# A change to a kernel

A Trainium2 kernel in raw Bass. Each change is traced through the code before it is run; then its result is given, and at the end why.

## The inputs

From the reference program:

~~~python
D_MODEL = 1024
BATCH = 1
SEQ = 256
DEPTH = 2
HEAD_DIM = 64
MOBA_HEADS = D_MODEL // (2 * HEAD_DIM)
MOBA_BLOCK = 256
MOBA_TOPK = 3
NSA_HEADS = D_MODEL // (2 * HEAD_DIM)
NSA_KV_GROUPS = 2
NSA_HEADS_PER_GROUP = NSA_HEADS // NSA_KV_GROUPS
NSA_CMP_BLOCK = 32
NSA_CMP_STRIDE = 16
NSA_CMP_HIDDEN = 256
NSA_SLC_BLOCK = 64
NSA_TOPN = 16
NSA_WINDOW = 512
NSA_FORCE_SCORE = 1e6
FOX_HEADS = D_MODEL // HEAD_DIM
D_FF = 4 * D_MODEL
REL_BUCKETS = 32
REL_MAX_DISTANCE = 1024
QUERY_BLOCK = 128
SEQ_ALIGN = MOBA_BLOCK
RMS_EPS = 1e-5
NEG_INF = -1e30
MOBA_W = MOBA_HEADS * HEAD_DIM
NSA_W = NSA_HEADS * HEAD_DIM
NSA_KV_W = NSA_KV_GROUPS * HEAD_DIM
EVEN_SPLITS = (MOBA_W, MOBA_W, MOBA_W, NSA_W) + (NSA_KV_W,) * 6 + (3 * NSA_HEADS,)
EVEN_IN = sum(EVEN_SPLITS)
FOX_W = FOX_HEADS * HEAD_DIM
ODD_SPLITS = (FOX_W, FOX_W, FOX_W, FOX_HEADS)
ODD_IN = sum(ODD_SPLITS)
N_BIAS_HEADS = MOBA_HEADS + NSA_HEADS
DEPTH_2 = 1
ATTN_HEADS = 8
ATTN_QK_DIM = 32
Q_BLOCK = 128
def setup_inputs(seed=0):
    out = dict(first_inputs(seed))
    for name, value in second_inputs(seed + 1).items():
        if name != "x":
            out[name + "_2"] = value
    return out
def setup_inputs(seed=0):
    import zlib
    import numpy as np
    out = dict(_drawn_inputs(seed))
    spreads = {}
    factors = {'mix_norm': 3.726,
     'cmp_pos_k': 7.781,
     'lambda_q1_2': 8.0,
     'lambda_k1_2': 8.0,
     'lambda_q2_2': 3.782,
     'lambda_k2_2': 34.928,
     'attn_subln_g_2': 2.985,
     'conv_b_2': 3.722,
     'ffn2_post_g_2': 3.587}
    for name, (base, spread) in spreads.items():
        noise = np.random.default_rng([zlib.crc32(name.encode()), seed]).standard_normal(out[name].shape)
        drawn = base * np.exp(spread * noise) if base else spread * noise
        out[name] = __import__('jax').numpy.asarray(drawn.astype(out[name].dtype))
    for name, factor in factors.items():
        out[name] = (out[name] * factor).astype(out[name].dtype)
    return out
~~~

## The kernel

This version passes the check below. Parts that the changes do not touch are left out, as marked.

~~~python
from contextlib import ExitStack
from itertools import groupby
import numpy as np
import concourse.bass as bass
from concourse import mybir
F32 = mybir.dt.float32
F32R = mybir.dt.float32r
BF16 = mybir.dt.bfloat16
ALU = mybir.AluOpType
ACT = mybir.ActivationFunctionType
AX = mybir.AxisListType.X
NEG = -1e30
D = 1024
KT = 8
T = 256
# ... lines 16 to 23 left out
def plan():
# ... lines 25 to 65 left out
    def ffn(p):
# ... lines 67 to 72 left out
        if p == "ffn1":
# ... lines 74 to 77 left out
    ffn("ffn1")
# ... lines 79 to 168 left out
MISC = 7
# ... lines 170 to 173 left out
    def wait_ge(self, sem, value):
        if self.met.get(sem.name, 0) < value:
            self.met[sem.name] = value
            self.g.wait_ge(sem, value)
# ... lines 178 to 180 left out
    def link(self, ins):
        ins.then_inc(self.step, 1)
        self.n += 1
    def settle(self):
        if self.n:
            self.wait_ge(self.step, self.n)
class Gemm:
    def __init__(self, name, kind, nt, nk, per, drain, kmajor=0, after=2, fixed=(), wide=False, ring=None):
        self.name, self.kind, self.nt, self.nk, self.per = name, kind, nt, nk, per
        self.drain, self.kmajor, self.after, self.fixed = drain, kmajor, after, fixed
        self.blocks, self.events = [], []
        self.bank, self.free, self.end, self.out, self.lows = {}, {}, {}, {}, {}
        self.lowered = name in ("up0", "up1", "gate1", "gate2", "ffn1")
# ... lines 194 to 231 left out
def gemms():
    return [
# ... lines 234 to 255 left out
        Gemm("gate1", "cols", 2 * F2, 8, 16, "ev_dve", wide=True), Gemm("ffn1", "cols", 8, F2, 11, "pg", wide=True, ring=4),
# ... lines 257 to 264 left out
        Gemm("mo", "cols", 8, 12, 16, "pg", kmajor=4, fixed=(3, 4, 0, 1, 2)),
# ... lines 266 to 272 left out
    for G in products:
# ... lines 274 to 299 left out
        for i, (n, k, c, at) in enumerate(G.order):
            left_chunk[c], left_pair[pair(n)] = i, i
        seen = set()
        G.first = chunk
        for i, (n, k, c, at) in enumerate(G.order):
# ... lines 305 to 318 left out
        at = G.events.index(early[-1])
        late = G.events[at + 1:]
        G.events = [x for x in G.events[:at] if x not in early]
# ... lines 322 to 325 left out
def stream_no(c, at=0):
    return 1 + at // 4 if c == 0 else 5 + at // 8 if c == 1 else 5 + c
SEMS = ("fsum dga dgp iw smv er ct0 ct1 gated iv ptd rl eps psa psb pss pr ysq ysum acc adt ah al blk blkh blkl bt0 bt1 const cq cts cum cva cvd cz d_c d_out d_scr d_v ea "
        "ev_act ev_dve rel low ex fah fal gemm gp gq gs gz h_down0 h_down1 h_eo h_oo hi lam_a lam_d lf lo mh ml mx na "
        "d_g warm warmed y0 acc0 split d_row ht_a ht_p z0 z1 s0 s1 pre fl fy fr o_v o_p fo nb_a nb_m nb_y nrm oa oh ol om pa pce pcm pcs pct pcx pg pmm pn_v psq pt ptc pv py q0 q1 q2 q3 r ra "
        "ra2 row rq ry ry2 sbq sc sd smu sp_a sp_e sp_l sp_u spl sq sqr step_act step_dve step_pool sx sy "
        "csd table tp v0 v1 w0 w1 w2 wt x0 x1 x2 x3 xh xl y1 yd yn zero zs").split()
def build(nc, wstream, cdram, vdram, xdram, scratch, out):
# ... lines 334 to 337 left out
    with ctx:
        S = {n: ctx.enter_context(nc.semaphore("s_" + n)) for n in SEMS}
        products = gemms()
        G = {p.name: p for p in products}
# ... lines 342 to 349 left out
        def place(name, n, dt=F32, at=None):
            size = n * (2 if dt == BF16 else 4)
            if at is None:
                o = top[0]
                top[0] += (size + 31) // 32 * 32
                assert top[0] <= nc.sbuf_usable_end, (name, top[0])
            else:
                o = at[0]
                at[0] += (size + 31) // 32 * 32
                assert at[0] <= at[1], (name, at)
            return nc.alloc_sbuf_tensor_at(name, [128, n], dt, offset=o)
        RAW = [place(f"raw{i}", CH) for i in range(RAWN)]
        WH = [place(f"wh{i}", CH, F32R) for i in range(HLN)]
        WL = [place(f"wl{i}", CH, F32R) for i in range(HLN)]
        H = place("h", KT * T)
        x_at = top[0]
        XB = place("xb", 2 * KT * T, F32R)
        XH, XL = XB[:, 0:KT * T], XB[:, KT * T:2 * KT * T]
        ah_at = top[0]
        al_at = ah_at + 4 * FF * T
        AB = place("ab", 2 * FF * T, F32R)
        AH, AL = AB[:, 0:FF * T], AB[:, FF * T:2 * FF * T]
        c_at = top[0]
        C = place("consts", NCONST)
        o = c_at + 4 * CONST_AT["ndist"][0]
        trir = place("trir", 384, F32R, at=[o, o + 1536])
        V = place("vecs", NVEC)
        identb = place("identb", 128, BF16)
        maskqb = place("maskqb", 128, BF16)
        maskkb = place("maskkb", 128, BF16)
        ndistb = place("ndistb", 384, BF16)
        slopeb = place("slopeb", 1024, BF16)
        ACC = place("acc", T)
        SQ = place("sq", 2 * T)
        RB = place("rb", T + 2)
        RT = place("rt", 2 * (T + 2))
        RQ = place("rq", T)
# ... lines 387 to 393 stand in the diff
        ACC2 = place("acc2", T)
        RB2 = place("rb2", T)
        f_at = [top[0], top[0] + 7 * 1536]
        PB = [place(f"pb{i}", 384) for i in range(4)]
        PT = [place(f"pt{i}", 384) for i in range(3)]
        TF = [place(f"tf{i}", 512, at=f_at) for i in range(4)]
        SG = [place(f"sg{i}", T, at=f_at) for i in range(2)]
        TMP = [place(f"tmp{i}", 512) for i in range(2)]
        def mid():
            return [top[0], nc.sbuf_usable_end]
        def over(hi):
            return [ah_at + 1024 * hi, ah_at + 1024 * FF], [al_at + 1024 * hi, al_at + 1024 * FF]
        ra, rl, m = *over(KT), mid()
        e_qm, e_km, e_qn = (place(n, 4 * T, at=ra) for n in ("e_qm", "e_km", "e_qn"))
        e_ks = place("e_ks", 2 * T, at=ra)
        late = [ra[0], ra[0] + 16 * T]
        e_r = place("e_r", 4 * T, at=ra)
        e_bt = place("e_bt", 16 * 256, at=rl)
        e_v = [place(f"e_v{i}", 792, at=m) for i in range(2)]
        e_blkh = place("e_blkh", 2 * 480, F32R, at=rl)
        e_blkl = place("e_blkl", 2 * 480, F32R, at=rl)
        e_hz = place("e_hz", 256, at=late)
        e_hs = [place("e_hs", 256, at=late), SMALL[:, 256:512]]
        e_ht = place("e_ht", 2 * 30, at=ra)
        e_hr = place("e_hr", 2 * 256, at=ra)
        e_kc = place("e_kc", 32, at=ra)
        e_vc = place("e_vc", 128, at=ra)
        e_pc = place("e_pc", 512, at=late)
        e_ptc = [place(f"e_ptc{i}", 256, at=ra) for i in range(2)]
        ra, rl, m = *over(KT + 4), mid()
        o_q = place("o_q", 8 * T, at=ra)
        o_k = place("o_k", 8 * T, at=rl)
# ... lines 426 to 447 left out
        DT, ADT, NA = CQ[:, 0:32], CQ[:, 32:64], CQ[:, 64:96]
# ... lines 449 to 452 left out
        PS = [ctx.enter_context(nc.psum_tensor(f"ps{i}", [128, 512], F32)) for i in range(8)]
# ... lines 454 to 463 left out
        def rbx(n, t=RB):
# ... lines 465 to 530 left out
        def act_gemm(e, p, after=None, drain=None, ahead=2, first=None):
# ... lines 532 to 541 left out
        def dve_gemm(e, p, behind, after=None, drain=None, ahead=2, first=None, between=None, tight=0):
# ... lines 543 to 555 left out
        def pe_chunk(e, c, at=0):
            e.wait_ge(S["lo"], stream_no(c, at))
            return WH[c % HLN], WL[c % HLN]
        def pe_cols(e, p, ks, xb, ready, after=None, part=slice(None), high=None):
# ... lines 560 to 639 left out
        def pe_quad(e, p, ready, after=None):
# ... lines 641 to 665 left out
        def act_split(e, n, k):
# ... lines 667 to 669 left out
            e.g.activation(XH[:, tile(k)], H[:, tile(k)], ACT.Copy, scale=gain(n, k)).then_inc(S["xh"], 1)
        def act_square(e, n, k):
            for i in range(sums_of(n)):
# ... lines 673 to 678 left out
                kw = {"scale": v_("final", k, 1)} if i else {}
# ... lines 680 to 699 left out
        def pe_finish(n, free, toks=True):
            def f(e):
# ... lines 702 to 710 left out
                o = PS[MISC]
# ... lines 712 to 720 left out
        def rsqrt_act(e, a, o):
            e.link(e.g.activation(o, a, ACT.Ln))
            e.settle()
            return e.g.activation(o, o, ACT.Exp, scale=-0.5)
        def rsqrt_sums(e, w, eps, no):
            e.wait_ge(S["eps"], 1)
            e.g.activation(RB[:, 0:w], PS[MISC][:, 0:w], ACT.Ln,
                           bias=EPS[:, 0:1] if eps == 1e-5 else EPS[:, 1:2]).then_inc(S["rl"], 1)
            e.wait_ge(S["rl"], no)
            return e.g.activation(RB[:, 0:w], RB[:, 0:w], ACT.Exp, scale=-0.5)
        def ln_no(n):
            return n + 1 if n < 4 else n
        def rsqrt_dve(e, a, b, o, factor=1.0):
            e.link(e.g.tensor_tensor(b, o, o, ALU.mult))
            e.settle()
            e.link(e.g.scalar_tensor_tensor(out=b, in0=b, scalar=-0.5 * factor, in1=a, op0=ALU.mult, op1=ALU.mult))
            e.settle()
            return e.g.scalar_tensor_tensor(out=o, in0=b, scalar=1.5 * factor, in1=o, op0=ALU.add, op1=ALU.mult)
        def norm_width(n, toks):
            return T + 2 if toks else T
        def dve_finish(n, eps, toks=True, then=None):
            def f(e):
                w = norm_width(n, toks)
                a, b = RT[:, 0:w], RT[:, T + 2:T + 2 + w]
                e.wait_ge(S["rl"], ln_no(n))
                e.link(e.g.tensor_scalar(a, PS[MISC][:, 0:w], eps, None, ALU.add))
                e.wait_ge(S["ry"], n + 1)
                rsqrt_dve(e, a, b, RB[:, 0:w]).then_inc(S["r"], 1)
# ... lines 749 to 752 left out
        def act_finish(n, eps, toks=True):
            def f(e):
                w = norm_width(n, toks)
                e.wait_ge(S["nrm"], n + 1)
                rsqrt_sums(e, w, eps, ln_no(n)).then_inc(S["ry"], 1)
            return f
        def scaled(value):
            def then(e):
                e.g.tensor_scalar(RQ[:, :], RB[:, 0:T], value, None, ALU.mult).then_inc(S["rq"], 1)
            return then
        def rt(tb):
            return RB[:, T + tb:T + tb + 1]
        def dve_to(p, dst, n, by=None):
            def drain(e, u):
# ... lines 767 to 772 left out
                src, r = two(PS[p.bank[u]][:, :]), rbx(2, RQ if by else RB)
# ... lines 774 to 787 left out
        def act_toks(p, dst, lo, n):
            def drain(e, tb):
                e.wait_ge(*p.end[tb])
                e.wait_ge(S["r"], n + 1)
                e.g.activation(dst[tb][:, lo:lo + p.nt], PS[p.bank[tb]][:, 0:p.nt], ACT.Copy,
                               scale=rt(tb)).then_inc(S["ev_act"], 1)
            return drain
        def act_quad(p, dst, n, split):
            def drain(e, u):
# ... lines 797 to 805 left out
                e.g.activation(to, src, ACT.Copy, scale=rt(tb)).then_inc(S["ev_act"], 1)
            return drain
        def dve_quad(p, dst, n, bias):
            def drain(e, u):
                if u < 2:
                    e.wait_ge(*p.end[u])
                    e.wait_ge(S["r"], n + 1)
                    e.g.scalar_tensor_tensor(out=dst[:, u * 16:u * 16 + 16], in0=PS[p.bank[u]][:, 0:16], scalar=rt(u),
                                             in1=bias, op0=ALU.mult, op1=ALU.add).then_inc(S["split"], 1)
# ... lines 815 to 841 left out
        def act_exp_biased(e, A, i):
            p = PB[i % 4]
            e.wait_ge(S["mx"], A.base + i + 1)
            e.g.activation(p[:, 0:128], p[:, 0:128], ACT.Exp, scale=-1.0, bias=nm(i)[:, 0:1], accum_out=sm(i)[:, 0:1])
            e.g.activation(p[:, 128:384], p[:, 128:384], ACT.Exp, scale=-1.0, bias=nm(i)[:, 1:2],
# ... lines 847 to 878 left out
        def dve_reciprocal(e, A, q):
            e.wait_ge(S["ex"], A.base + q + 1)
            e.g.reciprocal(rs(q), sm(q)).then_inc(S["iv"], 1)
# ... lines 882 to 905 left out
        def act_begin(e):
# ... lines 907 to 909 left out
            e.g.dma_start(V[:, KT:NVEC], vdram[:, KT:NVEC]).then_inc(S["d_v"], 16)
            e.g.preload_act_table_set("natural_log_exp_and_others")
            e.split = 2
            for k in range(KT):
                if k % 2 == 0:
                    s = quarters[k // 2]
                    e.wait_ge(S[f"q{k // 2}"], 16)
                    e.g.activation(WH[0][:, s], RAW[0][:, s], ACT.Copy).then_inc(S["hi"], 1)
                    e.wait_ge(S[f"x{k // 2}"], 16)
                act_split(e, 0, k)
            for i, s in enumerate(halves):
                e.wait_ge(S[f"v{i}"], 16)
                e.g.activation(WH[1][:, s], RAW[1][:, s], ACT.Copy).then_inc(S["hi"], 1)
            for s in halves:
                e.g.activation(Y[:, s], H[:, s], ACT.Square).then_inc(S["y0"], 1)
        def dve_begin(e):
            e.g.memset(identb[:, :], 0.0).then_inc(S["warm"], 1)
            e.split = 2
            for k in range(KT):
                if k % 2 == 0:
                    s = quarters[k // 2]
                    e.wait_ge(S["hi"], k // 2 + 1)
                    e.g.tensor_tensor(WL[0][:, s], RAW[0][:, s], f32(WH[0][:, s]), ALU.subtract).then_inc(S["lo"], 1)
                dve_split(e, 0, k)
            for i, s in enumerate(halves):
                e.wait_ge(S["hi"], 5 + i)
                e.g.tensor_tensor(WL[1][:, s], RAW[1][:, s], f32(WH[1][:, s]), ALU.subtract).then_inc(S["lo"], 1)
            e.wait_ge(S["y0"], 2)
            e.link(e.g.tensor_tensor(Y[:, 0:1024], Y[:, 0:1024], Y[:, 1024:2048], ALU.add))
            e.settle()
            e.link(e.g.tensor_tensor(Y[:, 0:512], Y[:, 0:512], Y[:, 512:1024], ALU.add))
            e.settle()
# ... lines 942 to 949 stand in the diff
            e.wait_ge(S["warmed"], 1)
            for dst, name in ((identb, "ident"), (maskqb, "maskq"), (maskkb, "maskk"), (ndistb, "ndist")):
                e.g.tensor_copy(dst[:, :], c_(name))
            for h in range(8):
                ins = e.g.tensor_scalar(slopeb[:, h * 128:h * 128 + 128], c_("ident"), 2.0 ** -(h + 1), 0.0, ALU.mult,
                                        ALU.add)
            e.link(ins)
            e.settle()
            for x, name in ((0, "tri"), (1, "tri"), (2, "ones")):
                ins = e.g.tensor_copy(trir[:, x * 128:x * 128 + 128], c_(name))
            ins.then_inc(S["const"], 1)
            e.wait_ge(S["d_v"], 16)
            e.g.tensor_tensor(g12[:, :], v_("final"), v_("f1pre"), ALU.mult).then_inc(S["const"], 1)
        EVEN = Attention(0, 24, (3, 4, MISC, 2), (5, 6), 0)
        def spread_bias(e, half):
            e.wait_ge(S["d_scr"], 16)
            hs = slice(2048 * half, 2048 * half + 2048)
            for a in range(8):
                src = bass.AP(scratch.tensor, 8 * half * 16 * 385 + 127 - 16 * a, [[384, 16], [16 * 385, 8], [1, 256]])
                e.g.dma_start(e_bt[16 * a:16 * a + 16, hs].rearrange("p (h s) -> p h s", h=8), src).then_inc(S[f"bt{half}"], 16)
        def sp_even(e):
            sp_gemm(e, G["r"])
            sp_gemm(e, G["qm"])
            sp_gemm(e, G["km"])
            for name in ("cmpk", "cmpv", "qn", "ks", "ev0"):
                sp_gemm(e, G[name])
            sp_gemm(e, G["ev1"])
            sp_gemm(e, G["eo"])
        hrv = e_hr[:, :].rearrange("p (j g c n) -> p j g c n", j=2, g=2, c=4)
        pcv = e_pc[:, :].rearrange("p (b h n) -> p b h n", b=2, h=8)
        erv = e_r[:, :].rearrange("p (i g t) -> p i g t", i=2, g=2)
        blk = [TMP[0], TF[3]]
# ... lines 982 to 1003 left out
        def act_even(e):
# ... lines 1005 to 1025 left out
            for i, name in enumerate(("cmpk", "cmpv")):
# ... lines 1027 to 1031 left out
                e.g.activation(e_hz[0:30, :], PS[p.bank[0]][0:30, 0:256], ACT.Exp, scale=-1.0).then_inc(S["cz"], 1)
# ... lines 1033 to 1041 left out
            for i in range(A.n + 4):
                if i == 2:
                    hi_to(e, G["eo"].first)
                if i == 5:
                    act_exp_biased(e, A, 5)
                    act_gemm(e, G["ev1"], drain=act_toks(G["ev1"], e_v, 512, 0), ahead=1)
                    for tb in range(2):
                        gz = e_v[tb][:, 768:792]
                        e.wait_ge(*G["ev1"].out[tb])
                        e.g.activation(gz, gz, ACT.Exp, scale=-1.0).then_inc(S["gz"], 1)
# ... lines 1052 to 1087 left out
        def dve_even(e):
# ... lines 1089 to 1107 left out
            for i, name in enumerate(("cmpk", "cmpv")):
# ... lines 1109 to 1114 left out
                e.link(e.g.reciprocal(hz, hz))
# ... lines 1116 to 1191 left out
        def dve_even_gates(e, tb):
# ... lines 1193 to 1196 left out
            e.g.reciprocal(gz, gz).then_inc(S["gated"], 1)
        def dve_even_sums(e, tb):
# ... lines 1199 to 1202 left out
            e.g.reciprocal(ss, ss).then_inc(S["pcs"], 1)
# ... lines 1204 to 1220 left out
        def pe_even(e):
# ... lines 1222 to 1227 left out
            for _ in range(64):
                ins = e.g.matmul(PS[MISC][:, 0:128], identb[:, :], identb[:, :], start=True, stop=True)
# ... lines 1230 to 1401 left out
        def dve_mlp(e, l):
# ... lines 1403 to 1415 left out
            def squared(e):
                e.g.tensor_tensor(RQ[:, :], RB[:, 0:T], RB[:, 0:T], ALU.mult).then_inc(S["rq"], 1)
# ... lines 1418 to 1435 left out
        ODD = Attention(24, 16, (3, 4, MISC, 2), (5, 6), 24)
# ... lines 1437 to 1450 left out
        def softplus_dve(e, o, z, n, act_a, act_l):
# ... lines 1452 to 1463 left out
            e.link(e.g.reciprocal(u, u))
# ... lines 1465 to 1497 left out
        def dve_odd(e):
# ... lines 1499 to 1506 left out
            def drain_q(e, u):
                dve_to(G["oq"], o_q, 2, by=3)(e, u)
                if u == 3:
                    e.wait_ge(S["cum"], 1)
                    e.g.tensor_scalar(TMP[1][0:16, 0:T], PS[MISC][0:16, 0:T], -1.0, None, ALU.mult).then_inc(S["cq"], 1)
# ... lines 1512 to 1532 left out
        def pe_odd(e):
            pe_quad(e, G["ov0"], x_ready(2), after=pe_finish(2, [(S["r"], 2)]))
            pe_cols(e, G["oq"], range(8), XB, x_ready(2), part=slice(0, 32))
            o = PS[MISC]
# ... lines 1537 to 1597 left out
        def sp_ffn(e, f):
            if f == 2:
                e.wait_ge(S["pv"], 48)
                e.g.dma_start(GR[:, :], vdram[:, NVEC:NVEC + D]).then_inc(S["d_row"], 16)
            sp_gemm(e, G[f"gate{f}"])
            for name in ("ffn1",) if f == 1 else ("fo0", "fo1"):
                sp_gemm(e, G[name])
        def f_no(f, j):
            return F2 * (f - 1) + j + 1
        def p_no(f):
            return f - 1 if f == 1 else 2
        def act_ffn(e, f):
            p, n = G[f"gate{f}"], 4 if f == 1 else 6
            def turn(j):
                e.wait_ge(S["gp"], f_no(f, j))
                e.g.activation(AH[:, tile(j)], TF[j % 4][:, 0:T], ACT.Copy).then_inc(S["fah"], 1)
            def silu(j):
                e.wait(p.done(j))
                if j >= 2:
                    e.wait_ge(S["gp"], f_no(f, j - 2))
                e.g.activation(SG[j % 2][:, :], TF[j % 4][:, 0:T], ACT.Silu).then_inc(S["gs"], 1)
            def drain(e, u):
                i = p.tiles[u][-1]
                j = i // 2
                if p.split(i):
                    if j >= 4:
                        e.wait_ge(S["fal"], f_no(f, j - 4))
                    act_low(e, p, u, TF[j % 4][:, i % 2 * T:i % 2 * T + T])
                if j and p.tiles[u][0] % 2 == 0:
                    silu(j - 1)
                if j > 1 and i % 2:
                    turn(j - 2)
                if f == 2 and i in TURNS:
                    g = TURNS.index(i)
                    e.wait_ge(S["ht_p"], g + 1)
# ... lines 1633 to 1639 stand in the diff
            def combined(e):
                e.wait_ge(S["ra"], 1)
                rsqrt_act(e, RT[:, 0:T], RB[:, 0:T]).then_inc(S["ry"], 1)
                e.wait_ge(S["ra2"], 1)
                rsqrt_act(e, TMP[0][:, 0:T], RB2[:, :]).then_inc(S["ry2"], 1)
            act_gemm(e, p, after=combined if f == 1 else act_finish(n, 1e-6, toks=False), drain=drain)
            if f == 1:
                act_post(e, G["ffn1"], p_no(f), rest)
                hi_to(e, G["mu"].first + 2)
                act_new_tiles(e, 0, 5)
            else:
                act_last(e, rest)
        def pool_ffn(e, f):
            for j in range(F2):
                e.wait_ge(S["gs"], f_no(f, j))
                e.g.tensor_tensor(TF[j % 4][:, 0:T], SG[j % 2][:, :], TF[j % 4][:, T:2 * T], ALU.mult).then_inc(S["gp"], 1)
            if f == 1:
                pool_post(e, G["ffn1"], p_no(f))
            else:
                pool_last(e)
        def dve_ffn(e, f):
            p, n = G[f"gate{f}"], 4 if f == 1 else 6
            def turn(j):
                e.wait_ge(S["fah"], f_no(f, j))
                e.g.tensor_tensor(AL[:, tile(j)], TF[j % 4][:, 0:T], f32(AH[:, tile(j)]), ALU.subtract).then_inc(S["fal"], 1)
            def drain(e, u):
                i = p.tiles[u][-1]
                j, tf = i // 2, TF[i // 2 % 4][:, :]
                if p.split(i):
                    src = tf
                    ins = dve_high(e, p, u, tf[:, i % 2 * T:i % 2 * T + T])
                    if i % 2 == 0:
# ... lines 1672 to 1683 left out
                if f == 1 and j == 2:
                    e.wait_ge(S["ry2"], 1)
                    e.link(rsqrt_dve(e, TMP[0][:, 0:T], TMP[0][:, T:2 * T], RB2[:, :]))
                k = j - 3
                if f == 1 and 0 <= k < KT:
                    if k == 0:
                        e.settle()
                        e.wait_ge(S["sq"], sq_no(4, KT - 1, 1))
                    e.g.scalar_tensor_tensor(out=H[:, tile(k)], in0=H[:, tile(k)], scalar=v_("final", k, 1), in1=RB2[:, :],
                                             op0=ALU.mult, op1=ALU.mult).then_inc(S["y1"], 1)
            def rest(e):
                turn(F2 - 2)
                turn(F2 - 1)
            def summed(e, u):
                q = G["ffn1"]
                if q.split(q.tiles[u][0]):
                    dve_high(e, q, u, Y[:, tile(u)]).then_inc(S["fsum"], 1)
            if f == 1:
                def after(e):
                    o = PS[MISC]
                    e.wait_ge(S["nrm"], 5)
                    e.link(e.g.tensor_scalar(SQ[:, 0:T], o[:, 0:T], 1e-5, 1e-6, ALU.add, ALU.mult))
                    e.settle()
                    e.link(e.g.tensor_tensor(SQ[:, 0:T], SQ[:, 0:T], o[:, T:2 * T], ALU.add))
                    e.g.tensor_scalar(TMP[0][:, 0:T], o[:, 0:T], 1e-5, None, ALU.add).then_inc(S["ra2"], 1)
                    e.settle()
                    a, b = RT[:, 0:T], RT[:, T + 2:2 * T + 2]
                    e.g.tensor_scalar(a, SQ[:, 0:T], 0.0, None, ALU.add).then_inc(S["ra"], 1)
                    e.wait_ge(S["ry"], 5)
                    rsqrt_dve(e, a, b, RB[:, 0:T]).then_inc(S["r"], 1)
            else:
                after = dve_finish(6, 1e-6, toks=False)
            dve_gemm(e, p, 1, after=after, drain=drain)
# ... lines 1717 to 1723 stand in the diff
            n = 4 if f == 1 else 6
            free = [(S["r"], 4)] if f == 1 else [(S["pr"], 2)]
            def ready(e, k):
                e.wait_ge(S["fal"], f_no(f, k))
            finish = pe_finish(n, free, toks=False)
            if f == 1:
                pe_cols(e, G["gate1"], range(8), XB, x_ready(n), after=finish)
                pe_cols(e, G["ffn1"], range(F2), AB, ready)
                pe_post(e, G["ffn1"], p_no(f), [(S["ra2"], 1)])
                return
            at = 0
            for g, n0 in enumerate(TURNS):
                pe_cols(e, G["gate2"], range(8), XB, x_ready(n), after=finish if g == 0 else None,
                        part=slice(at, 8 * (n0 - 1)), high=x_high(n) if g == 0 else None)
                at = 8 * (n0 - 1)
                pe_residual(e, g)
            pe_cols(e, G["gate2"], range(8), XB, x_ready(n), part=slice(at, None))
            pe_last(e, ready)
        def pe_residual(e, g):
            tb, half = g // 2, g % 2
            if g:
                e.wait_ge(S["ht_a"], g)
            else:
                e.wait_ge(S["r"], 7)
            for x in range(4):
                s = (4 * half + x) * T + tb * 128
                ins = e.g.transpose(PS[MISC][:, x * 128:x * 128 + 128], H[:, s:s + 128], c_("ident"))
            ins.then_inc(S["ht_p"], 1)
        def pe_last(e, ready):
            def thirds(p, k, c, at, tb):
                wh, wl = pe_chunk(e, c, at)
# ... lines 1755 to 1780 left out
        def act_last(e, rest):
# ... lines 1782 to 1788 left out
            for tb in range(2):
                square(1, tb)
                e.wait_ge(S["s1"], tb + 1)
                e.g.activation(RS[:, tb:tb + 1], SM[:, 2 + tb:3 + tb], ACT.Sqrt, scale=4.0 / D,
                               bias=NM[:, tb:tb + 1]).then_inc(S["fy"], 1)
# ... lines 1794 to 1796 left out
            e.g.activation(last, last, ACT.Copy, scale=RS[:, 1:2]).then_inc(S["fl"], 1)
# ... lines 1798 to 1810 left out
        def dve_last(e, rest):
# ... lines 1812 to 1816 left out
            def factor(tb):
                o = RS[:, tb:tb + 1]
                e.wait_ge(S["fy"], tb + 1)
                e.g.reciprocal(o, o).then_inc(S["fr"], 1)
# ... lines 1821 to 1832 left out
            factor(0)
            summed(1, 0)
            gained(1, 1)
            factor(1)
# ... lines 1837 to 1847 left out
                    e.wait_ge(S["psb"], 3 * at + pair + 1)
                else:
                    e.g.tensor_tensor(ACC[:, :], q[:, 0:T], q[:, T:2 * T], ALU.add).then_inc(S["psb"], 1)
                    e.wait_ge(S["psb"], 3 * at + pair + 1)
            e.wait_ge(S["pss"], 2 * at + 1)
            e.g.tensor_tensor(ACC[:, :], ACC[:, :], SQ[:, 0:T], ALU.add).then_inc(S["psq"], 1)
        def post_token(at, k):
            return S["pn_v"], KT * at + k + 1
        def act_post(e, p, at, first=None):
            def wide_squares(e, u):
                if u in (2, 4, 6):
                    pair = u // 2 - 1
                    e.wait_ge(S["fsum"], u)
                    if pair == 2:
                        e.wait_ge(S["psb"], 3 * at + 1)
                    e.g.activation(TMP[pair % 2][:, :], Y[:, pair * 512:pair * 512 + 512], ACT.Square).then_inc(S["psa"], 1)
                if u < 6:
                    act_low(e, p, u, Y[:, tile(u)])
                else:
                    e.wait_ge(*p.end[u])
                    x = slice(u % 2 * T, u % 2 * T + T)
                    e.g.activation(SQ[:, x], PS[p.bank[u]][:, x], ACT.Square).then_inc(S["pss"], 1)
            def squares(e, pair):
                e.wait_ge(*p.end[pair])
                ps = PS[p.bank[pair]]
                if pair < 3:
                    if pair == 2:
                        e.wait_ge(S["psb"], 3 * at + 1)
                    e.g.activation(TMP[pair % 2][:, :], ps[:, :], ACT.Square).then_inc(S["psa"], 1)
                else:
                    x = slice(0, T) if pair == 3 else slice(T, 2 * T)
                    e.g.activation(SQ[:, x], ps[:, x], ACT.Square).then_inc(S["pss"], 1)
# ... lines 1880 to 1887 stand in the diff
                act_split(e, n, k)
            for pair in range(4):
# ... lines 1890 to 1896 stand in the diff
                if p.split(k):
                    e.wait_ge(S["fsum"], k + 1)
                    src = Y[:, tile(k)]
                e.g.scalar_tensor_tensor(out=Y[:, tile(k)], in0=src,
                                         scalar=v_(gname, k, 1), in1=RB[:, 0:T], op0=ALU.mult,
                                         op1=ALU.mult).then_inc(S["pg"], 1)
# ... lines 1903 to 1910 stand in the diff
            scale(1)
            dve_split(e, 5 + at, 0)
            add(1)
            for k in range(2, KT):
                scale(k)
                add(k)
                dve_split(e, 5 + at, k - 1)
            dve_split(e, 5 + at, KT - 1)
            lo_to(e, G[("mu", "gate2")[at]].first + 2)
            e.wait_ge(S["ysq"], 4 * at + 4)
            e.link(e.g.tensor_tensor(Y[:, 0:1024], Y[:, 0:1024], Y[:, 1024:2048], ALU.add))
            e.settle()
            e.link(e.g.tensor_tensor(Y[:, 0:512], Y[:, 0:512], Y[:, 512:1024], ALU.add))
            e.settle()
            e.g.tensor_tensor(ACC[:, :], Y[:, 0:256], Y[:, 256:512], ALU.add).then_inc(S["ysum"], 1)
        def pe_post(e, p, at, free):
            o = PS[MISC]
            for t in free:
                e.wait(t)
            e.wait_ge(S["psq"], at + 1)
            e.g.matmul(o[:, 0:T], c_("ones1024"), ACC[:, :], start=True, stop=False)
            e.wait_ge(S["pss"], 2 * at + 2)
            e.g.matmul(o[:, 0:T], c_("ones1024"), SQ[:, T:2 * T], start=False, stop=True).then_inc(S["pmm"], 1)
            pe_idle(e, p, at)
        def pe_idle(e, p, at):
            wh, _ = pe_chunk(e, p.first + p.chunks)
# ... lines 1937 to 1943 stand in the diff
            e.g.dma_start(out[:, 512:D], HT[:, 512:D]).then_inc(S["d_out"], 16)
            e.wait_ge(S["o_p"], 1)
            e.g.dma_start(out[:, 0:512], HT[:, 0:512]).then_inc(S["d_out"], 16)
            e.wait_ge(S["o_v"], 3)
            e.g.dma_start(out[:, D:D + 256], HT[:, D:D + 256]).then_inc(S["d_out"], 16)
            e.wait_ge(S["d_out"], 80)
        MIX = Attention(40, 16, (MISC, 2), (5,), 40, every=2)
        OB, YB, NB, DB = 0, 1, 6, (3, 4)
        ROUNDS = 13
        MIXED = MIXK
        NORMS = [("grp", 0), ("sub", 0), ("sub", 1), ("grp", 1), ("sub", 2), ("sub", 3)]
        def late_steps(i):
            return ([("grp", g, i - 4 * g - 3) for g in range(2) if 1 <= i - 4 * g - 3 <= 4]
                    + [("sub", s, i - 2 * s - 2) for s in range(4) if 1 <= i - 2 * s - 2 <= 4])
        def nb_no(kind, s):
            return NORMS.index((kind, s)) + 1
        def mixed_no(t):
            return MIXED.index(t) + 1
        def eb(p, x):
            return m_eb[2 * (p % 2) + x]
        def diagonal(i, x):
            d = m_d[i % 2] if i else m_first
            return [d[:, 256 * x + 128 * tb:256 * x + 128 * tb + 128] for tb in range(2)]
        def cbt(h):
            return m_cbt[:, h // 8 * 384:h // 8 * 384 + 384]
        def sp_mixer(e):
            for name in ("mu", "mz", "mv", "mq", "mk", "mo"):
                sp_gemm(e, G[name])
        def act_mixer(e):
            def silu_u(pair):
                for f in (2 * pair, 2 * pair + 1):
                    e.wait_ge(S["cvd"], f + 1)
                    e.g.activation(uv[:, f, 3:259], TF[f % 4][:, 0:T], ACT.Silu).then_inc(S["cts"], 1)
            def drain_u(e, slot):
# ... lines 1978 to 1980 left out
                if 0 <= pair < 6:
                    e.wait(G["mu"].out[pair])
                    e.wait_ge(S["zero"], 3)
                    for f in (2 * pair, 2 * pair + 1):
                        if f >= 4:
                            e.wait_ge(S["cts"], f - 4 + 1)
                        e.g.activation(TF[f % 4][:, 0:T], uv[:, f, 0:T], ACT.Identity, scale=v_("convw", 4 * f, 1),
                                       bias=v_("convb", f, 1)).then_inc(S["cva"], 1)
# ... lines 1989 to 1991 left out
            def drain_z(e, pair):
# ... lines 1993 to 1997 left out
                if pair == 3:
                    e.g.preload_act_table_set("natural_log_exp_and_others")
            def act_decay(e, p):
                for x in range(2):
# ... lines 2002 to 2006 left out
                    e.g.activation(m[:, 0:256], PS[DB[x]][:, 0:256], ACT.Exp, bias=NA[:, h:h + 1])
                    e.g.activation(m[:, 256:384], PS[DB[x]][:, 256:384], ACT.Exp,
                                   bias=NA[:, 16 + h:17 + h]).then_inc(S["sx"], 1)
# ... lines 2010 to 2013 left out
            def first_factor(e, no, a, o):
                e.wait_ge(S["nb_m"], no)
                e.wait_ge(S["eps"], 1)
                e.link(e.g.activation(o, PS[NB][:, 0:T], ACT.Ln, bias=EPS[:, 1:2]))
                e.g.activation(a, PS[NB][:, 0:T], ACT.Identity, bias=EPS[:, 1:2]).then_inc(S["nb_a"], 1)
                e.settle()
                e.g.activation(o, o, ACT.Exp, scale=-0.5).then_inc(S["nb_y"], 1)
# ... lines 2021 to 2043 left out
            for i in range(ROUNDS):
                if i == 1:
                    hi_to(e, G["mo"].first + 2)
                for j in (2 * i, 2 * i + 1):
                    if j < A.n:
# ... lines 2049 to 2052 left out
                        e.g.activation(p[:, 0:128], PS[b][:, 0:128], ACT.Exp, bias=nm(j)[:, 0:1], accum_out=sm(j)[:, 0:1])
                        e.g.activation(p[:, 128:384], PS[b][:, 128:384], ACT.Exp, bias=nm(j)[:, 1:2],
# ... lines 2055 to 2057 left out
                if i < 8:
# ... lines 2059 to 2061 left out
                    for tb, d in enumerate(diagonal(i, 1)):
                        ins = e.g.activation(d, c_("ident"), ACT.Copy, scale=rs(2 * i + 1)[:, tb:tb + 1])
                    ins.then_inc(S["dga"], 1)
                for kind, s, step in late_steps(i):
                    if (kind, step) == ("grp", 1):
                        if s:
                            e.wait_ge(S["yn"], 4 * s)
                        first_factor(e, nb_no("grp", s), TMP[1][:, 0:T], RB[:, 0:T])
                if i + 2 < 8:
                    act_decay(e, i + 2)
                s = (i - 3) // 2
                if i % 2 and 0 <= s < 4:
                    e.wait_ge(S["pv"], A.pv_base + 2 * s + 2)
                    e.g.activation(m_oa[:, tile(s)], PS[OB][:, 0:256], ACT.Copy).then_inc(S["oa"], 1)
                if i == 6:
                    first_factor(e, nb_no("sub", 0), RT[:, 0:T], RB2[:, :])
                    state_highs(0, 1)
                elif i == 7:
                    state_highs(2, 3)
                    e.wait_ge(S["om"], 1)
                    first_factor(e, nb_no("sub", 1), RT[:, 0:T], RB2[:, :])
                    head_high(0)
                elif i == 8:
                    head_high(1)
                    first_factor(e, nb_no("sub", 2), RT[:, 0:T], RB2[:, :])
                elif i == 9:
                    state_highs(4, 5)
                    head_high(2)
                elif i == 10:
                    e.wait_ge(S["om"], 3)
                    first_factor(e, nb_no("sub", 3), RT[:, 0:T], RB2[:, :])
                    state_highs(6, 7)
                elif i == 11:
# ... lines 2095 to 2101 stand in the diff
        def pool_mixer(e):
            e.wait_ge(*G["ffn1"].end[7])
            e.g.memset(uv[:, :, 0:3], 0.0).then_inc(S["zero"], 1)
            e.g.memset(f32(m_ct[:, :]), 0.0).then_inc(S["zero"], 1)
            def weighted(p):
                m = eb(p, 0)
                e.wait_ge(S["sx"], 2 * p + 1)
                e.wait(G[f"cb{p // 4}"].out[0])
                e.g.tensor_tensor(m[:, :], m[:, :], cbt(2 * p), ALU.mult).then_inc(S["smu"], 1)
            def gated(k):
                y = Y[:, tile(k)]
                e.wait_ge(S["yd"], k + 1)
                e.wait_ge(S["zs"], 4)
                e.link(e.g.tensor_tensor(y, y, m_zs[:, tile(k)], ALU.mult))
            def squared(k):
                acc, y = (ACC, ACC2)[k // 4][:, :], Y[:, tile(k)]
                e.settle()
                if k % 4 == 0:
                    e.g.tensor_tensor(acc, y, y, ALU.mult).then_inc(S["gq"], 1)
                else:
                    sq = SQ[:, (k % 2) * T:(k % 2) * T + T]
                    e.link(e.g.tensor_tensor(sq, y, y, ALU.mult))
                    e.settle()
                    e.wait_ge(S["gq"], k)
                    e.g.tensor_tensor(acc, acc, sq, ALU.add).then_inc(S["gq"], 1)
            weighted(0)
            weighted(1)
            gated(0)
            A = MIX
            for i in range(ROUNDS):
                if i < 8:
                    e.wait_ge(S["iv"], A.base + i + 1)
# ... lines 2134 to 2152 left out
            pool_post(e, G["mo"], 1)
        def dve_mixer(e):
# ... lines 2155 to 2198 left out
            o = PS[MISC][0:16, 128:512]
# ... lines 2200 to 2202 left out
            e.g.tensor_scalar(NA, PS[MISC][:, 0:32], -1.0, None, ALU.mult).then_inc(S["na"], 1)
# ... lines 2204 to 2233 left out
            def group_factor(s):
                e.wait_ge(S["nb_y"], nb_no("grp", s))
                e.link(rsqrt_dve(e, TMP[1][:, 0:T], TMP[1][:, T:2 * T], RB[:, 0:T]))
                e.settle()
            def normed(*tiles):
                for k in tiles:
                    y = Y[:, tile(k)]
                    e.wait_ge(S["gq"], k // 4 * 4 + 4)
                    e.g.scalar_tensor_tensor(out=y, in0=y, scalar=v_("ssmg", k, 1), in1=RB[:, 0:T], op0=ALU.mult,
# ... lines 2243 to 2246 left out
            def head_norm(s):
                oa = m_oa[:, tile(s)]
                e.wait_ge(S["nb_y"], nb_no("sub", s))
                e.link(rsqrt_dve(e, RT[:, 0:T], RT[:, T + 2:2 * T + 2], RB2[:, :]))
# ... lines 2251 to 2257 left out
            lo_to(e, G["mo"].first)
            skipped(0)
            A = MIX
            for i in range(ROUNDS):
# ... lines 2262 to 2272 left out
                if i < 8:
                    j = 2 * i
                    e.wait_ge(S["ex"], A.base + j + 1)
                    e.g.reciprocal(rs(j), sm(j)).then_inc(S["iv"], 1)
                    e.wait_ge(S["ex"], A.base + j + 2)
                    e.link(e.g.reciprocal(rs(j + 1), sm(j + 1)))
                    e.settle()
                    e.g.tensor_scalar(rs(j + 1), rs(j + 1), LAM[:, 2:3], None, ALU.mult).then_inc(S["iw"], 1)
                if i == 0:
                    lo_to(e, G["mo"].first + 1)
                if i == 5:
                    group_factor(0)
                elif i == 6:
                    normed(0, 1)
                elif i == 7:
                    normed(2, 3)
                    head_norm(0)
                    group_lows(2, 3)
                    head_norm(1)
                    mixed_low(e, 0, m_oa[:, tile(0)])
                elif i == 8:
                    group_factor(1)
                    mixed_low(e, 1, m_oa[:, tile(1)])
                elif i == 9:
                    normed(4, 5)
                    head_norm(2)
                elif i == 10:
                    normed(6, 7)
                    group_lows(4, 5)
                    mixed_low(e, 2, m_oa[:, tile(2)])
                elif i == 11:
                    group_lows(6, 7)
                    head_norm(3)
                    lo_part(e, G["mo"].first + 3, 0)
                    lo_part(e, G["mo"].first + 3, 1)
                elif i == 12:
                    mixed_low(e, 3, m_oa[:, tile(3)])
                    lo_part(e, G["mo"].first + 3, 2)
                    lo_part(e, G["mo"].first + 3, 3)
                if i == 1:
                    lo_part(e, G["mo"].first + 2, 0)
                if 1 <= i <= 3:
# ... lines 2315 to 2321 stand in the diff
            pe_quad(e, G["mv"], x_ready(5))
            pe_cols(e, G["mq"], range(8), XB, x_ready(5))
            o = PS[MISC]
            e.wait_ge(S["adt"], 1)
            e.wait_ge(S["r"], 6)
            e.g.matmul(o[:, 0:16], c_("tri"), ADT[:, 0:16], start=True, stop=True)
            e.g.matmul(o[:, 16:32], c_("tri"), ADT[:, 16:32], start=True, stop=True)
            sums, tri = o[0:16, 128:512], f32(trir[:, :])
            e.wait_ge(S["const"], 1)
            e.g.matmul(sums[:, 0:256], ADT[:, 0:16], tri[:, 128:384], start=True, stop=False, skip_group_check=True)
            e.g.matmul(sums[:, 128:384], ADT[:, 16:32], tri[:, 0:256], start=False, stop=True,
                       skip_group_check=True).then_inc(S["cum"], 1)
            e.wait_ge(S["cts"], 12)
            for x in range(4):
                tb, half, p = x // 2, x % 2, G[f"xt{x}"]
                e.wait(p.free[0])
                for f in range(4):
                    ft = half * 4 + f
                    ins = e.g.transpose(PS[p.bank[0]][:, f * 128:f * 128 + 128], uv[:, ft, 3 + tb * 128:131 + tb * 128],
                                        c_("ident"))
                ins.then_inc(S["gemm"], 1)
            for g in range(2):
                p = G[f"cb{g}"]
                o = PS[p.bank[0]]
                bm, cm = uv[:, 8 + g, 3:259], uv[:, 10 + g, 3:259]
                e.wait(p.free[0])
                e.g.matmul(o[:, 0:256], bm[:, 0:128], cm, start=True, stop=True)
                e.g.matmul(o[:, 256:384], bm[:, 128:256], cm[:, 128:256], start=True, stop=True).then_inc(S["gemm"], 1)
            pe_decay(e, 0)
            pe_cols(e, G["mk"], range(8), XB, x_ready(5), part=slice(0, 4))
            pe_decay(e, 1)
            pe_cols(e, G["mk"], range(8), XB, x_ready(5), part=slice(4, 16))
# ... lines 2354 to 2362 left out
            def begun(*tiles):
                for t in tiles:
                    at = 4 * MIXK.index(t)
                    pe_cols(e, G["mo"], MIXK, AB, ready, part=slice(at, at + 4))
# ... lines 2367 to 2391 left out
            pe_cols(e, G["mo"], MIXK, AB, ready, part=slice(48, None))
            pe_post(e, G["mo"], 1, [(S["ex"], 56)])
# ... lines 2394 to 2552 left out
~~~

## The check

Each version is built for the chip and then run in the instruction-level simulator with its race detector on. The run must end, and the outputs must be finite and agree with the reference within bounds. A version can fail by a data race, a semaphore race, a deadlock, NaN or inf, wrong values, a read of memory that it has not written, or a refusal by the build. The simulator fills memory that was never written with NaN and refuses most reads of bytes that still belong to an earlier tile.

## Change 1, to the kernel above

~~~diff
--- before.py
+++ after.py
@@ -387,7 +387,7 @@
         NM = place("nm", 16)
         SM = place("sm", 16)
         RS = place("rs", 16)
-        EPS = place("eps", 4)
+        EPS = place("eps", 2)
         CQ = place("cq", 144)
         SMALL = place("small", 512)
         g12 = place("g12", 8)
@@ -942,8 +942,7 @@
             e.g.tensor_tensor(ACC[:, :], Y[:, 0:256], Y[:, 256:512], ALU.add).then_inc(S["acc0"], 1)
         def pool_begin(e):
             e.g.memset(EPS[:, 0:1], 1e-5)
-            e.g.memset(EPS[:, 1:2], 1e-6)
-            e.g.memset(EPS[:, 2:3], 4e-6).then_inc(S["eps"], 1)
+            e.g.memset(EPS[:, 1:2], 1e-6).then_inc(S["eps"], 1)
             e.wait_ge(S["d_v"], 16)
         def pool_constants(e):
             e.wait_ge(S["d_c"], 16)
@@ -1633,7 +1632,7 @@
                     e.g.activation(HT[:, g * 512:g * 512 + 512], PS[MISC][:, :], ACT.Copy).then_inc(S["ht_a"], 1)
                 if i == 2 * F2 - 1:
                     silu(j)
-                    e.g.preload_act_table_set("sqrt_and_others")
+                    e.g.preload_act_table_set(("abs_reciprocal_sqrt_and_small", "sqrt_and_others")[f - 1])
             def rest(e):
                 turn(F2 - 2)
                 turn(F2 - 1)
@@ -1717,7 +1716,7 @@
             if f == 1:
                 dve_gemm(e, G["ffn1"], 1, first=rest, drain=summed)
                 lo_to(e, G["mu"].first + 1)
-                dve_post(e, G["ffn1"], p_no(f))
+                dve_post(e, G["ffn1"], p_no(f), 0.5)
             else:
                 dve_last(e, rest)
         def pe_ffn(e, f):
@@ -1880,8 +1879,7 @@
             act_gemm(e, p, drain=wide_squares if p.wide else squares, first=first)
             e.wait_ge(S["pmm"], at + 1)
             e.wait_ge(S["eps"], 1)
-            e.g.activation(RT[:, 0:T], PS[MISC][:, 0:T], ACT.Sqrt, scale=(4.0, 1.0)[at],
-                           bias=EPS[:, 2 - at:3 - at]).then_inc(S["py"], 1)
+            e.g.activation(RB[:, 0:T], PS[MISC][:, 0:T], ACT.Abs_reciprocal_sqrt, bias=EPS[:, 1:2]).then_inc(S["py"], 1)
         def act_new_tiles(e, at, n):
             for k in range(KT):
                 e.wait(post_token(at, k))
@@ -1890,7 +1888,8 @@
                 s = slice(pair * 512, pair * 512 + 512)
                 e.g.activation(Y[:, s], H[:, s], ACT.Square).then_inc(S["ysq"], 1)
             e.g.preload_act_table_set("natural_log_exp_and_others")
-        def dve_post(e, p, at):
+        def dve_post(e, p, at, factor):
+            a, b = RT[:, 0:T], RT[:, T + 2:2 * T + 2]
             gname = ("f1post", "mixpost")[at]
             def scale(k):
                 src = PS[p.bank[p.unit(k)]][:, T * (k % 2):T * (k % 2) + T]
@@ -1903,8 +1902,10 @@
             def add(k):
                 e.wait_ge(S["pg"], KT * at + k + 1)
                 e.g.tensor_tensor(H[:, tile(k)], H[:, tile(k)], Y[:, tile(k)], ALU.add).then_inc(S["pn_v"], 1)
+            e.wait_ge(S["pmm"], at + 1)
+            e.link(e.g.tensor_scalar(a, PS[MISC][:, 0:T], 1e-6, None, ALU.add))
             e.wait_ge(S["py"], at + 1)
-            e.g.reciprocal(RB[:, 0:T], RT[:, 0:T]).then_inc(S["pr"], 1)
+            rsqrt_dve(e, a, b, RB[:, 0:T], factor).then_inc(S["pr"], 1)
             e.wait_ge(S["pr"], at + 1)
             scale(0)
             add(0)
@@ -1937,7 +1938,7 @@
             to = G["mu" if at == 0 else "gate2"]
             o = PS[to.bank[0]]
             e.wait(to.free[0])
-            for i in range(21):
+            for i in range(27):
                 e.g.matmul(o[:, 0:T], wh[:, 0:128], AH[:, tile(i % 8)], start=True, stop=True)
         def sp_end(e):
             e.wait_ge(S["o_v"], 1)
@@ -2095,7 +2096,7 @@
                     head_high(3)
                 if i == 10:
                     hi_to(e, G["mo"].first + 3)
-            e.g.preload_act_table_set("sqrt_and_others")
+            e.g.preload_act_table_set("abs_reciprocal_sqrt_and_small")
             act_post(e, G["mo"], 1)
             hi_to(e, G["gate2"].first + 2)
             act_new_tiles(e, 1, 6)
@@ -2315,7 +2316,7 @@
                     lo_part(e, G["mo"].first + 2, i)
             dve_gemm(e, G["mo"], 1)
             lo_to(e, G["gate2"].first + 1)
-            dve_post(e, G["mo"], 1)
+            dve_post(e, G["mo"], 1, 1.0)
         def pe_mixer(e):
             pe_cols(e, G["mu"], range(8), XB, x_ready(5), after=pe_finish(5, [(S["pr"], 1)]), high=x_high(5))
             pe_cols(e, G["mz"], range(8), XB, x_ready(5))
~~~

### Trace

1. The hunks, in order.
- Line 390: `EPS` shrinks from 4 to 2 columns.
- `pool_begin`: the memset of `EPS[:, 2:3]` goes and the `S["eps"]` increment moves to the `EPS[:, 1:2]` memset.
- `act_ffn` drain: the preload becomes `abs_reciprocal_sqrt_and_small` for f = 1 and stays `sqrt_and_others` for f = 2.
- `dve_ffn`: `dve_post` gets `factor` 0.5.
- `act_post`: `Sqrt` into `RT` becomes `Abs_reciprocal_sqrt` into `RB[:, 0:T]`. It reads `PS[MISC][:, 0:T]` with bias `EPS[:, 1:2]` and increments `py`.
- `dve_post`: new parameter `factor`, views `a = RT[:, 0:256]` and `b = RT[:, 258:514]`.
- `dve_post`: a new wait on `pmm`, a new VectorE read of `PS[MISC][:, 0:T]`, and `rsqrt_dve` in place of `reciprocal`, incrementing `pr`.
- `pe_idle`: 27 filler matmuls instead of 21, into `PS[to.bank[0]]`.
- `act_mixer`: the preload name changes.
- `dve_mixer`: `dve_post` gets `factor` 1.0.

2. `EPS`. `place` rounds to 32 bytes: 16 bytes and 8 bytes both take 32, so no later address moves. Does any printed reader still use column 2? `rsqrt_sums` reads columns 0 and 1, `first_factor` column 1, and the new activation column 1. The only printed user of `EPS[:, 2 - at:3 - at]` was the removed line. `eps` still reaches 1, on the last memset, and `act_post` keeps `e.wait_ge(S["eps"], 1)` ahead of its read.

3. The new function and table set. The Trainium skill does not say whether `Abs_reciprocal_sqrt` or that set name is accepted by the build. The index `[f - 1]` is right: f = 1 leads to `act_post`, and f = 2 leads to `act_last`, which still uses `ACT.Sqrt`. Acceptance cannot be decided from the printed lines, so the verdict does not rest on it.

4. Arithmetic. Let m be the mean square in `PS[MISC]`, a = m + 1e-6, and o ≈ 1/sqrt(a). `rsqrt_dve` forms `b = o*o`, then `b = (b * -0.5*factor) * a`, then `o = (b + 1.5*factor) * o`. That is factor · o · (1.5 − 0.5·a·o²), one Newton step times `factor`. For at = 0 the old value was 1/sqrt(4m + 4e-6) = 0.5/sqrt(m + 1e-6), and `factor` 0.5 gives the same. For at = 1 the old bias was `EPS[:, 1:2]` at scale 1.0, giving 1/sqrt(m + 1e-6), and `factor` 1.0 agrees. The values are preserved.

5. Views. `RT` has `2 * (T + 2)` = 516 columns. `a` covers 0 to 255 and `b` covers 258 to 513, disjoint and inside the tile. One PSUM input, fp32 SBUF output on VectorE: legal. `a` is linked, and the `e.settle()` inside `rsqrt_dve` after the first `tensor_tensor` covers both links before `a` is read as `in1`.

6. The two readers of bank `MISC` = 7, at = 0 (after `ffn1`).
- TensorE, `pe_post`: the second matmul into `o[:, 0:T]` ends with `.then_inc(S["pmm"], 1)`, so `pmm` goes 0 → 1.
- ScalarE, `act_post`: `e.wait_ge(S["pmm"], at + 1)`, the `eps` wait (met long before), then the activation reads `PS[MISC][:, 0:T]` and increments `py` on completion.
- VectorE, `dve_post`: `e.wait_ge(S["pmm"], at + 1)`, then `tensor_scalar(a, PS[MISC][:, 0:T], 1e-6, None, ALU.add)`, and only afterwards `e.wait_ge(S["py"], at + 1)`.

Is the VectorE read ordered against the ScalarE read? Both are released by the same increment, `pmm` = 1. The `py` wait stands after the VectorE read. ScalarE waits on nothing that the `tensor_scalar` increments: it increments only VectorE's own step semaphore. The hunk prints the wait, the read and the `py` wait consecutively, so no hidden line lies between them. Both cover bank 7, columns 0 to 255, all 128 partitions, so all four quadrants.

The Trainium skill, "PSUM — Partial Sum Buffer", states that two different engines on one bank and quadrant at the same time raise a collision error, that a ScalarE read with a VectorE read counts, and that the hardware does not arbitrate. This pair is unordered on one bank.

7. Comparison with the printed neighbours. `dve_finish` does the same add from `PS[MISC]`, behind `e.wait_ge(S["rl"], ln_no(n))`, and `rl` is incremented by the `Ln` activation that reads the bank. There the VectorE read follows the completion of the ScalarE read. `first_factor` keeps both reads of `PS[NB]` on ScalarE. In `after` for f = 1 only VectorE reads `o`, and `combined` works from SBUF. Before the change `dve_post` did not touch bank 7. The new read is the one printed place where two engines read it on the same release.

8. The second trip, at = 1 (after `mo`). `pmm` goes 1 → 2, both engines wait for 2, and `py` ≥ 2 is again waited for after the read. The conflict repeats.

9. The write of `RB` by ScalarE. Earlier VectorE readers of `RB` (gate1 drains at at = 0, `normed` at at = 1) must be done. ScalarE waits on `pmm`. `pe_post` waits `psq` ≥ at + 1, which the last add into `ACC` increments. At at = 0, TensorE's `ffn1` matmuls wait on `fal`, which VectorE's `turn` increments inside and after the gate drains. The drain lines 1672 to 1683 are left out, so this chain cannot be completed from the print. No fault is shown here.

10. The write of `a` and `b` by VectorE. The last users of `RT` before the two calls are `after` and `head_norm` on VectorE, and `combined` and `first_factor` on ScalarE. VectorE waited `ry` ≥ 5 and `nb_y` for those, which ScalarE increments after its `RT` access. Formerly ScalarE wrote `RT` at this point, and now the writer is the engine that last read it, behind the `pmm` wait.

11. Release of bank 7 to TensorE. The next writers wait `(S["pr"], 1)` in `pe_mixer` and `(S["pr"], 2)` in `pe_ffn`. `pr` is incremented once per call by the last instruction of `rsqrt_dve`, which follows the settle on the PSUM read and the `py` wait. Both reads are complete by then, and the counts 1 and 2 are unchanged.

12. Deadlock. `pmm` depends on `psq` and `pss`. Already the old `py` wait at this spot depended on `pmm`, so the new wait adds no cycle.

13. `pe_idle`. `i` runs 0 to 26, with `tile(i % 8)` in 0 to 7 (i = 26 gives tile 2). Same bank, same `to.free[0]` wait, no semaphore, `start=True` each time. Only the duration grows.

14. Weighing. Values, shapes, counts and space hold. The unknown is whether the build accepts the new function and set name. The fault that the printed lines show is the VectorE read of `PS[MISC]` placed before the `py` wait, unordered against ScalarE's read of the same bank. The missing order is structural and holds on every schedule. It is met first at at = 0, after `ffn1`. The forecast is a PSUM bank conflict reported as a race.

Verdict before the run: it fails with a data race (chance of passing: 17 in 100).

### Result

The version failed with a data race.

~~~text
PsumBankConflict: PSUM bank conflict (core 0): Activation READ(ps7) and the earlier DVE READ(ps7) both use PSUM bank 7, partitions 0-31, and nothing orders them: the earlier instruction is DVE instruction #847 and engine Activation is only synchronized with DVE instructions through #844.
Prior Instruction I-4856 : DVE TensorScalarPtr wait:S[s_pmm]>=1 out=[dt.float32@rt_72_set:[[516, 128], [1, 256]]] in=[dt.float32@ps7_set:[[512, 128], [1, 256]], 0.000001] op0=AluOpType.add reverse0=False op1=AluOpType.bypass reverse1=False apply_transpose=False is_tensor_scalar_addr=False is_scalar_tensor_tensor=False is_tensor_tensor_scan=False negate_second_output=False  update:S[s_step_dve]++1
Current Instruction I-2608 : ACT Activation wait:S[s_pmm]>=1 out=[dt.float32@rb_71_set:[[258, 128], [1, 256]]] in=[dt.float32@ps7_set:[[512, 128], [1, 256]], dt.float32@eps_77_set+1:[[2, 128], [1, 1]], 1, 0] func=ActivationFunctionType.Abs_reciprocal_sqrt  update:S[s_py]++1
~~~

## Trying a fix

Step 6 found this fault: DVE #847 (`TensorScalarPtr`) and the `Abs_reciprocal_sqrt` activation both read bank 7 after `S[s_pmm]>=1`, and Activation is synchronized only through #844. The repair must wait for `py` before the new read; `py` already implies `pmm`.

~~~diff
--- before.py
+++ after.py
@@ -1903,7 +1903,6 @@
                 e.wait_ge(S["pg"], KT * at + k + 1)
                 e.g.tensor_tensor(H[:, tile(k)], H[:, tile(k)], Y[:, tile(k)], ALU.add).then_inc(S["pn_v"], 1)
-            e.wait_ge(S["pmm"], at + 1)
+            e.wait_ge(S["py"], at + 1)
             e.link(e.g.tensor_scalar(a, PS[MISC][:, 0:T], 1e-6, None, ALU.add))
-            e.wait_ge(S["py"], at + 1)
             rsqrt_dve(e, a, b, RB[:, 0:T], factor).then_inc(S["pr"], 1)
             e.wait_ge(S["pr"], at + 1)
~~~

The VectorE read now follows completion of the ScalarE read, which itself follows `pmm`, on both calls of `dve_post`. No count or address changes, and `settle` in `rsqrt_dve` still covers the write of `a`. ScalarE does not wait for this VectorE read, so no cycle arises. The remaining risk is a fault that the stop hid: the values of `Abs_reciprocal_sqrt`, or the ScalarE write of `RB` against a left-out reader. A pass is likely. Chance of passing: 86 in 100.

The patched version passed the check.

The pass confirms the forecast: with the `py` wait first, the VectorE read follows the ScalarE read, and no hidden fault showed in the `RB` write or the `Abs_reciprocal_sqrt` values (simulator only; the patched version was not run on a chip). The patch cures the fault in both calls of `dve_post`. It gives up only the overlap of the two bank reads, which the bank rule forbids. No hunk was tested alone. The word "must" in the try is too strong: a wait on ScalarE, before the activation, for an increment attached to the VectorE read would order the pair as well.

## Why change 1 failed

The rule comes from the Trainium skill, "PSUM — Partial Sum Buffer": two engines on one bank and quadrant at once collide, read against read included. Before the change, `act_post` read the bank behind the same wait safely, because `dve_post` took its factor from `RT`, after `py`, and did not read `PS[MISC]`.

A run on a chip could go wrong too: by that page overlapping reads raise a collision error and mostly return wrong data (not run for this kernel).

The trace in hindsight. Step 6 decided it, and it holds. The runs settle step 3: the build accepted `Abs_reciprocal_sqrt` and the set name, and the patched version ran to its end with them. The second occurrence in step 8 (at = 1) was not reached by the failing run, since the check stopped at the first; the patched version ran that call in the repaired order. Step 9 rested on left-out drain lines; the patched version keeps the same ScalarE write of `RB` behind `pmm`, and the detector raised nothing there. The agreement of the outputs bears out step 4. The trace named no second fault, and none showed.

To carry over. When a change adds an access to a PSUM bank and quadrant that another of TensorE, ScalarE and VectorE also reads or writes, check that one access is ordered after the completion of the other, directly or through a chain of waits. A shared wait on the producing matmul's semaphore does not order two readers, and two engines' reads of one bank and quadrant at the same time collide.
